# A change to a kernel

A Trainium2 kernel in Tile for eight cores. Each change is traced through the code before it is run; then its result is given, and at the end why.

## The inputs

From the reference program:

~~~python
D_MODEL = 1024
BATCH = 1
SEQ = 256
DEPTH = 2
CHUNK = 64
Q_BLOCK = 128
EPS = 1e-6
A_HEADS = 8
A_NOPE = 64
A_ROPE = 32
A_VDIM = 64
A_QLORA = 256
A_KVLORA = 128
ROPE_THETA = 10000.0
B_HEADS = 4
B_DIM = 64
POOL_WINDOWS = (2, 4, 8, 16)
POOL_CH = 64
A_WIDTH = A_HEADS * A_VDIM
B_WIDTH = B_HEADS * B_DIM
C_WIDTH = len(POOL_WINDOWS) * POOL_CH
D_MIX = A_WIDTH + B_WIDTH + C_WIDTH
A_IN = A_QLORA + A_KVLORA + A_ROPE
B_IN = 3 * B_WIDTH
D_IN = A_IN + B_IN + C_WIDTH
N_GROUPS = 4
EXPERTS_PER_GROUP = 8
TOP_K_INNER = 2
D_EXPERT = 256
kernel_name = 'hybrid_mla_stickbreak_pool_hmoe'
_drawn_inputs = setup_float32
def setup_float32(seed: int = 0) -> dict:
    key = jax.random.key(0)
    ks = jax.random.split(key, 20)
    L, D = DEPTH, D_MODEL
    def nrm(k, shape, fan_in):
        return jax.random.normal(k, shape, jnp.float32) * (fan_in ** -0.5)
    def gain(k, shape):
        return 1.0 + 0.02 * jax.random.normal(k, shape, jnp.float32)
    return {
        'x': jax.random.normal(ks[0], (BATCH, SEQ, D), jnp.float32),
        'norm1_g': gain(ks[1], (L, D)),
        'w_in': nrm(ks[2], (L, D, D_IN), D),
        'q_norm_g': gain(ks[3], (L, A_QLORA)),
        'w_uq': nrm(ks[4], (L, A_QLORA, A_HEADS * (A_NOPE + A_ROPE)), A_QLORA),
        'kv_norm_g': gain(ks[5], (L, A_KVLORA)),
        'w_ukv': nrm(ks[6], (L, A_KVLORA, A_HEADS * (A_NOPE + A_VDIM)), A_KVLORA),
        'pool_w': nrm(ks[7], (L, len(POOL_WINDOWS), POOL_CH, POOL_CH), POOL_CH),
        'pool_scale': gain(ks[8], (L, C_WIDTH)),
        'w_out': nrm(ks[9], (L, D_MIX, D), D_MIX),
        'norm2_g': gain(ks[10], (L, D)),
        'w_group': nrm(ks[11], (L, D, N_GROUPS), D),
        'b_group': 0.01 * jax.random.normal(ks[12], (L, N_GROUPS), jnp.float32),
        'w_expert': nrm(ks[13], (L, D, N_GROUPS * EXPERTS_PER_GROUP), D),
        'b_expert': 0.01 * jax.random.normal(ks[14], (L, N_GROUPS * EXPERTS_PER_GROUP), jnp.float32),
        'w_gate': nrm(ks[15], (L, N_GROUPS, EXPERTS_PER_GROUP, D, D_EXPERT), D),
        'w_up': nrm(ks[16], (L, N_GROUPS, EXPERTS_PER_GROUP, D, D_EXPERT), D),
        'w_down': nrm(ks[17], (L, N_GROUPS, EXPERTS_PER_GROUP, D_EXPERT, D), D_EXPERT),
        'final_g': gain(ks[18], (D,)),
    }
def setup_float32(seed=0):
    import zlib
    import numpy as np
    out = dict(_drawn_inputs(seed))
    spreads = {}
    factors = {'q_norm_g': 8.0, 'kv_norm_g': 2.823, 'b_group': 3.026, 'final_g': 8.481, 'b_expert': 3.218}
    for name, (base, spread) in spreads.items():
        noise = np.random.default_rng([zlib.crc32(name.encode()), seed]).standard_normal(out[name].shape)
        drawn = base * np.exp(spread * noise) if base else spread * noise
        out[name] = __import__('jax').numpy.asarray(drawn.astype(out[name].dtype))
    for name, factor in factors.items():
        out[name] = (out[name] * factor).astype(out[name].dtype)
    return out
def setup_inputs():
    return {k: jnp.asarray(v).astype(jnp.bfloat16) for k, v in setup_float32(0).items()}
~~~

## The kernel

This version passes the check below. Parts that the changes do not touch are left out, as marked.

~~~python
import numpy as np
import concourse.bass as bass
from concourse import mybir
BF = mybir.dt.bfloat16
F16 = mybir.dt.float16
F32 = mybir.dt.float32
U16 = mybir.dt.uint16
ALU = mybir.AluOpType
ACT = mybir.ActivationFunctionType
AX = mybir.AxisListType
ALLC = ("core_a", "core_b", "hbm")
# ... lines 12 to 17 stand in the diff
        "w_ukv": (None, None, ALLC),
        "w_out": (None, None, ALLC),
# ... lines 20 to 28 left out
for _n, _w in (("ident", 128), ("nident", 128), ("ident_big", 128), ("mneg", 128), ("lneg", 128), ("neg8", 128),
               ("utri", 128), ("ones", 128), ("iota1", 32)):
# ... lines 31 to 33 left out
def _consts():
    p = np.arange(128)[:, None]
    c = np.arange(128)[None, :]
    a = np.zeros((128, C16_W), np.float16)
    def put(n, v):
        a[:, C16[n][0]:C16[n][1]] = v
    put("ident", p == c)
    put("nident", -1.0 * (p == c))
    put("ident_big", BIG * (p == c))
# ... lines 43 to 51 stand in the diff
        t = np.arange(256)
        full = ((t[None, :] - t[:, None] >= 0) & (t[None, :] - t[:, None] < w)) / np.minimum(t + 1.0, w)[None, :]
        full = full - np.eye(256)
        wm[g, :, 0:256] = full[0:128]
        wm[g, :, 256:384] = full[128:256, 128:256]
    pos = np.arange(256, dtype=np.float32)
    inv = 10000.0 ** (-np.arange(0, 32, 2, dtype=np.float32) / 32)
    ang = inv[:, None] * pos[None, :]
    cos, sin = np.cos(ang), np.sin(ang)
# ... lines 61 to 67 stand in the diff
    mk[0, 0] = -BIG * (t < 64)
    mk[1, 0] = -BIG * ((t >= 128) & (t < 192))
    mk[0, 1] = BIG * ((t >= 64) & (t < 128))
    mk[1, 1] = BIG * (t >= 192)
    return a, es, wm, f32c, mk
def kernel(tc, ins, outs):
    nc = tc.nc
    a16, es_np, wm_np, f32_np, mk_np = _consts()
    cc_d = nc.inline_tensor(np.concatenate([a16.view(np.uint16), f32_np.view(np.uint16)], 1), name="cc")
    es_d = nc.inline_tensor(es_np, name="es")
# ... lines 78 to 80 left out
    idb_d = nc.inline_tensor(np.eye(128).astype(ml_dtypes.bfloat16), name="idb")
# ... lines 82 to 84 left out
    with tc.sbuf_pool(name="cst", bufs=1) as cp, tc.sbuf_pool(name="wk", bufs=1) as wk, tc.sbuf_pool(name="wp", bufs=6) as wp, \
# ... lines 86 to 89 left out
        def psB(shape=(128, 512), dt=F32):
            return ppb.tile(list(shape), dt, tag="psb", name="psb")
        x = ins["x"]
        xt = cp.tile([128, 2, 1024], BF, name="xt")
        xo = cp.tile([32, 1024], BF, name="xo")
        xsl = cp.tile([128, 2, 128], BF, name="xsl")
        idb = cp.tile([128, 128], BF, name="idb")
        cct = cp.tile([128, C16_W + 520], U16, name="cct")
        c16 = cct[:, 0:C16_W].bitcast(F16)
        cf = cct[:, C16_W:C16_W + 520].bitcast(F32)
        es = cp.tile([32, 1024], F16, name="es")
        rows1 = cp.tile([16, 128], BF, name="rows1")
        rows2 = cp.tile([32, 128], BF, name="rows2")
        rowsq = cp.tile([8, 128], BF, name="rowsq")
        wA = [cp.tile([128, 8, 672], BF, name=f"wA{l}") for l in range(2)]
        pid = nc.sync.partition_id()
        nc.scalar.dma_start(out=idb[:], in_=idb_d[:, :])
        nc.scalar.dma_start(out=rows1[:], in_=ins["norm1_g"].rearrange("l (k p) -> (l k) p", p=128))
        nc.sync.dma_start(out=xo[:], in_=x[0, bass.ds(nc.sync.snap(pid * 32), 32), :])
# ... lines 109 to 113 left out
        nc.scalar.preload_act_table_set("natural_log_exp_and_others")
        nc.scalar.dma_start(out=rowsq[0:4, :], in_=ins["q_norm_g"].rearrange("l (k p) -> (l k) p", p=128))
        nc.scalar.dma_start(out=rowsq[4:6, :], in_=ins["kv_norm_g"].rearrange("l (k p) -> (l k) p", p=128))
        warm = cp.tile([128, 512], BF, name="warm")
# ... lines 118 to 127 stand in the diff
        epst = {}
        for key, v in (("1", EPS), ("k", EPS * EPS), ("q", 96 * EPS * EPS), ("1024", 1024 * EPS)):
            epst[key] = cp.tile([128, 1], F32, name=f"eps{key}")
            nc.gpsimd.memset(epst[key][:], v)
        def keep_warm(n, after=None):
            pw_ = psB()
            for i in range(n):
# ... lines 135 to 140 stand in the diff
        wo = [cp.tile([128, 8, 128], BF, name=f"wo{l}") for l in range(2)]
        wr = [cp.tile([128, 36], BF, name=f"wr{l}") for l in range(2)]
        wrf = [cp.tile([128, 36], F32, name=f"wrf{l}") for l in range(2)]
        pw = [cp.tile([64, 32], BF, name=f"pw{l}") for l in range(2)]
        bias = cp.tile([128, 2, 36], BF, name="bias")
        wgu = [[None] * 4 for l in range(2)]
        wd = [cp.tile([128, 4, 2, 1024], BF, name=f"wd{l}") for l in range(2)]
        gbc = cp.tile([128, 128], BF, name="gbc")
        wmt = cp.tile([128, 384], F16, name="wmt")
        qk = [cp.tile([98, 2, 256], (F32, F16)[l], name=f"qk{l}") for l in range(2)]
# ... lines 151 to 157 left out
        def gate(n, behind):
            tc.add_manual_dep(bulk[n], behind.ins.name, SYNC, reason="bulk pacing behind an exchange")
        def load_attn(l):
# ... lines 161 to 164 left out
            for a, b in ((wA[l][:, :, 448:512], w[:, :, bass.ds(hb * 64 + 416, 64)]),
                         (wA[l][:, :, 512:576], w[:, :, bass.ds(hb * 64 + 672, 64)]),
                         (wA[l][:, :, 576:608], w[:, :, bass.ds(pid * 32 + 928, 32)]),
                         (wA[l][:, :, 608:672], w[:, :, bass.ds(hb * 64 + 1184, 64)])):
# ... lines 169 to 172 left out
        def load_small(l, eng):
            eng.dma_start(out=wuq[l][:, :, 0:96], in_=ins["w_uq"][l].rearrange("(k p) c -> p k c", p=128))
            eng.dma_start(out=wukv[l][:], in_=ins["w_ukv"][l])
        def swaps(l):
# ... lines 177 to 179 left out
            e.tensor_copy(wuq[l][:, :, 96:112], wuq[l][:, :, 80:96])
            e.tensor_copy(wuq[l][:, :, 112:128], wuq[l][:, :, 64:80])
        def load_small2(l, eng, eng2):
            nc.sync.dma_start(out=pw[l][:], in_=ins["pool_w"][l, bass.ds(hb, 1), :, bass.ds((pid % 2) * 32, 32)].rearrange("a c d -> (a c) d"))
# ... lines 184 to 187 left out
            eng2.dma_start(out=wr[l][:, 0:32], in_=ins["w_expert"][l])
            eng2.dma_start(out=wr[l][:, 32:36], in_=ins["w_group"][l])
# ... lines 190 to 210 left out
        nc.sync.dma_start(out=xsl[:], in_=x[0, :, bass.ds(nc.sync.snap(pid * 128), 128)].rearrange("(t p) d -> p t d", p=128))
        pq_(out=bias[:, :, 0:32], in_=ins["b_expert"][:, :].unsqueeze(0).broadcast_to([128, 2, 32]))
        pq_(out=bias[:, :, 32:36], in_=ins["b_group"][:, :].unsqueeze(0).broadcast_to([128, 2, 4]))
        pq_(out=es[:], in_=es_d[:, :])
# ... lines 215 to 219 left out
        nc.sync.dma_start(out=gbc[:], in_=ins["final_g"][bass.ds(nc.sync.snap(pid * 128), 128)].unsqueeze(0).broadcast_to([128, 128]))
        load_moe(1)
        def C(n, rows=128):
            return c16[0:rows, C16[n][0]:C16[n][1]]
        gp = ps((128, 1024), BF)
# ... lines 225 to 227 left out
        def act(o, i, f, **kw):
            return nc.scalar.activation(o, i, f, **kw)
        def rsq(o, i, key, scale=1.0, n=128):
            act(o, i, ACT.Ln, bias=epst[key][0:n, :], scale=scale)
            return act(o, o, ACT.Exp, scale=-0.5)
        xg = cp.tile([128, 8, 256], F16, name="xg0")
        x_all = cp.tile([128, 8, 2, 128], F16, name="x_all")
        nxt = cp.tile([128, 8, 256], F16, name="nxt")
        ssq_all = cp.tile([128, 8, 2], F32, name="ssq_all")
        PT = cp.tile([128, 8, 256], F16, name="PT")
        ssq = wk.tile([128, 2], F32, name="ssq")
        junk = PT[:, 0:4, :].rearrange("p r t -> p (r t)")
        def load_x(k2, e):
            tp = ps((128, 1024), BF)
            for t in range(2):
                for kk in range(2):
                    k = 2 * k2 + kk
                    nc.tensor.transpose(tp[:, kk * 256 + t * 128:kk * 256 + t * 128 + 128], xt[:, t, k * 128:(k + 1) * 128], idb[:])
            for kk in range(2):
                k = 2 * k2 + kk
                src = tp[:, kk * 256:kk * 256 + 256]
                if e == 0:
                    act(xg[:, k, :], src, ACT.Copy, scale=g1c[:, k:k + 1])
                else:
                    nc.vector.tensor_scalar_mul(xg[:, k, :], src, g1c[:, k:k + 1])
        def square_x(t):
            act(junk, xt[:, t, :], ACT.Square, accum_out=ssq[:, t:t + 1])
# ... lines 255 to 257 left out
        gsl = cp.tile([128, 4], F32, name="gsl")
        def prep_gains():
            gp2 = psB((128, 1024), BF)
            nc.tensor.transpose(gp2[:, 0:32], rows2[:], idb[0:32, 0:32])
# ... lines 262 to 272 stand in the diff
            nc.vector.tensor_scalar_mul(gcq[:, 0:4], gq_p[:, 0:4], 96 ** -0.5)
            nc.vector.tensor_copy(gcq[:, 4:6], gq_p[:, 4:6])
        xres = [cp.tile([128, 256], F32, name=f"xres{i}") for i in range(2)]
        xr16 = [cp.tile([128, 256], F16, name="xr16")] * 2
        every = cp.tile([128, 8, 256], F16, name="every")
        lg_all = cp.tile([128, 8, 74], F32, name="lg_all")
        rec = cp.tile([128, 8, 128], F16, name="rec")
        va = cp.tile([128, 2, 128], F16, name="va")
        lat = cp.tile([128, 8, 32], F16, name="lat")
        nc.gpsimd.memset(va[:], 1.0)
        nc.gpsimd.memset(lat[:], 0.0)
        def gather(dst, src, pat, how="repeat"):
            with tc.collective(replica_groups=G8, shared_outs=[dst], sems=1) as cc:
                (recv,) = cc.sems
# ... lines 287 to 295 stand in the diff
        for l in range(2):
# ... lines 297 to 314 stand in the diff
                i = 0
                for xx in parts:
                    for k in range(8):
                        nc.tensor.matmul(p[:, 0:256], wA[l][:, k, c0:c0 + 128], xx[:, k, :], start=(i == 0), stop=(i == n - 1))
                        i += 1
                return p
            qkl = qk[l]
            ch = wk.tile([128, 3, 256], F16, name="ch")
            sq = wk.tile([128, 3, 256], F16, name="sq")
            def latent(p, c):
                g = gcq[:, 4 + l:5 + l] if c == 2 else gcq[:, 2 * l + c:2 * l + c + 1]
                nc.vector.tensor_scalar_mul(ch[:, c, :], p[:, 0:256], g)
                act(sq[:, c, :], p[:, 0:256], ACT.Square, scale=0.25)
            one = (hi,)
            if l == 0:
                xoT = wk.tile([128, 8, 32], F32, name="xoT")
                xop = wk.tile([128, 2, 8, 32], F16, name="xop")
                sqo = wk.tile([128, 8, 32], BF, name="sqo")
                tpo = psB((128, 1024), BF)
                for k in range(8):
                    nc.tensor.transpose(tpo[:, k * 32:k * 32 + 32], xo[:, k * 128:k * 128 + 128], idb[0:32, 0:32])
                tpv = tpo[:, 0:256].rearrange("p (k t) -> p k t", k=8)
                nc.vector.tensor_tensor(xoT[:], tpv, g1c[:, 0:8].unsqueeze(2).broadcast_to([128, 8, 32]), ALU.mult)
# ... lines 338 to 343 stand in the diff
                r1 = wk.tile([128, 32], F32, name="r1")
                rsq(r1[:], px[:, 0:32], "1", scale=1.0 / 1024)
                cols = (256, 0, 128, 384)
                pl = psB()
                for h in range(2):
                    for j in range(4):
# ... lines 350 to 369 stand in the diff
                nc.vector.tensor_tensor(kr_t[:], ca[0:64, 3, :], cf[0:64, bass.ds(nc.vector.snap(pid_v * 32), 32)], ALU.mult)
                kr_f = wk.tile([32, 32], F32, name="kr_f")
                nc.vector.tensor_tensor(kr_f[:], kr_t[0:32, :], kr_t[32:64, :], ALU.add)
                nc.vector.tensor_copy(lat[0:32, 6, :], kr_f[:])
# ... lines 374 to 396 stand in the diff
                nc.tensor.matmul(z[:, 0:256], bqk[64:128, 1, 0:128], bqk[64:128, 0, 0:256], start=True, stop=False, skip_group_check=True)
                nc.tensor.matmul(z[:, 256:384], bqk[64:128, 1, 128:256], bqk[64:128, 0, 128:256], start=False, stop=False, skip_group_check=True)
                nc.tensor.matmul(z[:, 0:128], C("ident_big"), C("mneg"), start=False, stop=False, skip_group_check=True)
                nc.tensor.matmul(z[:, 256:384], C("ident_big"), C("mneg"), start=False, stop=True, skip_group_check=True)
            vu = wk.tile([128, 2, 96], F16, name="vu")
            def proj_vu():
                pvu = psB()
# ... lines 404 to 407 left out
                for t in range(2):
                    act(vu[:, t, :], pvu[:, t * 96:t * 96 + 96], ACT.Copy, scale=rt_tok[:, t:t + 1])
            csq = wk.tile([128, 256], F32, name="csq")
            if l == 0:
                p4 = proj(384, one)
                nc.vector.tensor_tensor(bqk[64:128, 0, :], p4[64:128, 0:256], rbc[64:128, :], ALU.mult)
                p5 = proj(512, one)
                nc.vector.tensor_tensor(bqk[64:128, 1, :], p5[0:64, 0:256], rbc[0:64, :], ALU.mult)
# ... lines 416 to 422 stand in the diff
                pv = ps()
                for t in range(2):
                    for e in range(4):
                        nc.tensor.matmul(pv[32 * e:32 * e + 32, t * 64:t * 64 + 64], la[:, 4 * t + e, 0, :], wukv[l][:, 64:128], start=True, stop=True,
                                         tile_position=(0, 32 * e))
                nc.vector.tensor_tensor(qkl[64:96, 1, :].rearrange("p (r t) -> p r t", r=8), la[0:32, :, 6, :], la[0:32, :, 7, :], ALU.add)
                nc.vector.tensor_tensor(csq[64:128, :], pq[64:128, 0:256], cf[64:128, 0:256], ALU.mult)
# ... lines 430 to 436 stand in the diff
                nc.tensor.matmul(pkb[0:64, 0:256], ec[:, 0, 0:64], dgef, start=False, stop=True)
                pk = psB()
# ... lines 439 to 450 stand in the diff
                nc.tensor.matmul(pqb[:, 0:256], ec[:, 1, :], dgef, start=False, stop=True)
                pq = ps()
                for c in range(2):
# ... lines 454 to 467 stand in the diff
            nc.tensor.matmul(sc[:, 128:384], qTl[:, 128:256], kTl[:, 0:256], start=True, stop=True)
# ... lines 469 to 474 stand in the diff
            az = wk.tile([128, 384], F16, name="az")
            act(ez[:], z[:, 0:384], ACT.Exp, scale=0.125)
            nc.vector.tensor_scalar_min(ez[:], ez[:], float(2.0 ** 60))
            act(lz[:], ez[:], ACT.Ln, bias=1.0)
            mx = wk.tile([128, 2], F32, name="mx")
            dgm = wk.tile([128, 2, 128], BF, name="dgm")
            for t in range(2):
                a, b = ((0, 128), (128, 384))[t]
                nc.vector.tensor_reduce(mx[:, t:t + 1], sc[:, a:b], AX.X, ALU.max)
                nc.vector.tensor_scalar_mul(dgm[:, t, :], C("nident"), mx[:, t:t + 1])
# ... lines 485 to 488 left out
            else:
                pv = ps()
                for t in range(2):
                    nc.tensor.matmul(pv[:, 128 + t:129 + t], sq[:, 2, t * 128:t * 128 + 128], C("ones")[:, 0:1], start=True, stop=False)
# ... lines 493 to 495 left out
                rsq(rk[:], pv[:, 128:130], "k", scale=0.125)
# ... lines 497 to 499 left out
            nc.tensor.matmul(sT[:, 0:256], onesbb[:], dgmf, start=False, stop=False, skip_group_check=True)
            nc.tensor.matmul(sT[:, 256:384], onesbb[:], dgmf[:, 128:256], start=False, stop=True, skip_group_check=True)
            pT = wk.tile([128, 384], F16, name="pT")
            act(pT[:], sT[:, 0:384], ACT.Exp)
            nc.vector.scalar_tensor_tensor(sp[:], z[:, 0:384], 0.125, lz[:], ALU.mult, ALU.max)
            nc.tensor.matmul(z[:, 0:256], C("lneg"), sp[:, 0:256], start=False, stop=False, skip_group_check=True)
            nc.tensor.matmul(z[:, 256:384], C("lneg"), sp[:, 256:384], start=False, stop=False, skip_group_check=True)
            nc.tensor.matmul(z[:, 128:256], C("neg8"), sp[:, 256:384], start=False, stop=True, skip_group_check=True)
            act(az[:], z[:, 0:384], ACT.Exp, scale=0.125)
            pd = psB()
            nc.tensor.matmul(pd[0:64, 0:256], vu[:, 0, 32:96], wmt[:, 0:256], start=True, stop=False)
            nc.tensor.matmul(pd[0:64, 128:256], vu[:, 1, 32:96], wmt[:, 256:384], start=False, stop=True)
            dT = wk.tile([64, 256], F16, name="dT")
            nc.vector.tensor_copy(dT[:], pd[0:64, 0:256])
            mixed = wk.tile([128, 256], F16, name="mixed")
# ... lines 515 to 519 left out
            pyc = psB()
            nc.tensor.matmul(pyc[0:32, 0:256], pw[l][:], dT[:], start=True, stop=True)
# ... lines 522 to 528 stand in the diff
            nc.vector.tensor_tensor(mixed[0:64, :], pya[0:64, 0:256], den[:], ALU.mult)
            nc.vector.tensor_scalar_mul(mixed[96:128, :], pyc[0:32, 0:256], gcol[0:32, R_PS + l:R_PS + l + 1])
            nc.vector.tensor_copy(mixed[64:96, :], pyb[0:32, 0:256])
            gather(every[:], mixed[:], "R p f -> S p R f")
            if l == 0:
                tpx = ps((128, 1024), BF)
# ... lines 535 to 538 left out
            prep_late(l)
            pT2 = ps()
# ... lines 541 to 547 stand in the diff
            act(sqx[:], xn[:], ACT.Square)
            plg = ps()
            for t in range(2):
                nc.tensor.matmul(plg[:, t * 37:t * 37 + 36], xn[:, t * 128:t * 128 + 128], wrf[l][:], start=True, stop=True)
            for t in range(2):
                nc.tensor.matmul(plg[:, t * 37 + 36:t * 37 + 37], sqx[:, t * 128:t * 128 + 128], onesb, start=True, stop=True)
# ... lines 554 to 556 left out
            pK = psB()
            for t in range(2):
# ... lines 559 to 565 stand in the diff
            ls = wk.tile([128, 2, 37], F32, name="ls")
# ... lines 567 to 613 stand in the diff
                for rr in range(4):
                    r = h * 4 + rr
                    for t in range(2):
# ... lines 617 to 670 stand in the diff
            hT = wk.tile([128, 2, 128], F16, name="hT")
            nc.vector.tensor_copy(hT[:].rearrange("p f s -> p (f s)"), ph[:, 0:256])
            ysl = wk.tile([128, 8, 128], F16, name="ysl")
            for hh in range(2):
                py = ps()
                for f in range(2):
                    for e in range(4):
                        last_dn = nc.tensor.matmul(py[32 * e:32 * e + 32, :], hT[:, f, 32 * e:32 * e + 32], wd[l][:, e, f, hh * 512:hh * 512 + 512],
                                         start=(f == 0), stop=(f == 1), tile_position=(0, 32 * e))
                dst = ysl[:, hh * 4:hh * 4 + 4, :].rearrange("p r d -> p (r d)")
                if hh == 0:
                    nc.vector.tensor_copy(dst, py[:])
                else:
# ... lines 684 to 691 stand in the diff
            s2 = wk.tile([128, 2], F32, name="s2")
            pxx = ps()
            if l == 0:
# ... lines 695 to 701 stand in the diff
                sqy = wk.tile([128, 256], BF, name="sqy")
                act(sqy[:], xm[:], ACT.Square)
                pq2 = ps()
                for t in range(2):
                    nc.tensor.matmul(pq2[:, t:t + 1], sqy[:, t * 128:t * 128 + 128], onesb, start=True, stop=True)
# ... lines 707 to 709 left out
            else:
                for t in range(2):
                    for r in range(8):
                        nc.tensor.matmul(pxx[:, t * 128:t * 128 + 128], PT[:, r, t * 128:t * 128 + 128], rec[:, r, :], start=(r == 0), stop=(r == 7))
                xf = wk.tile([128, 256], F32, name="xf")
                for t in range(2):
                    tsl = slice(t * 128, t * 128 + 128)
                    nc.vector.tensor_tensor(xf[:, tsl], pxx[:, tsl], xk[:, t, :], ALU.add)
                    nc.vector.tensor_tensor(pay[:, tsl], xf[:, tsl], gbc[:], ALU.mult)
                    act(junk[:, 0:128], xf[:, tsl], ACT.Square, accum_out=s2[:, t:t + 1])
            with tc.collective(replica_groups=G8, shared_outs=[nxt[:], ssq_all[:]], sems=2) as cc:
                c1, c2 = cc.sems
                i1 = cc.remote_dma_broadcast_einops(nxt[:], pay[:], remote_sem=c1, repeat="R p f -> S p R f")
                i2 = cc.remote_dma_broadcast_einops(ssq_all[:], s2[:], remote_sem=c2, repeat="R p f -> S p R f")
# ... lines 724 to 734 stand in the diff
        ob = xt
# ... lines 736 to 743 stand in the diff
~~~

## The check

Each version is built for the chip and then run in the instruction-level simulator with its race detector on. The run must end, and the outputs must be finite and agree with the reference within bounds. A version can fail by a data race, a semaphore race, a deadlock, NaN or inf, wrong values, a read of memory that it has not written, or a refusal by the build. The simulator fills memory that was never written with NaN and refuses most reads of bytes that still belong to an earlier tile. Tile gives a tile its slot at its first write; tiles of one tag take their slots in the order in which the code first writes them, while other ready work may be reordered; a deadlock over slots is found when the kernel is built.

## Change 1, to the kernel above

~~~diff
--- before.py
+++ after.py
@@ -12,6 +12,8 @@
 G8 = [list(range(8))]
 EPS = 1e-6
 BIG = 60000.0
+PB = 1024.0
+GB = 2.0 ** 60
 def input_shard_spec():
     return {
         "w_uq": (None, None, ALLC),
@@ -43,9 +45,9 @@
     put("mneg", -BIG * (p >= c))
     put("lneg", -8.0 * (p >= c))
     put("neg8", -8.0)
-    put("utri", p <= c)
+    put("utri", (p <= c) + PB * (p == c))
     put("ones", 1.0)
-    put("iota1", np.arange(1, 33)[None, :])
+    put("iota1", np.arange(1, 33)[None, :] + PB)
     es = ((np.arange(1024)[None, :] // 32) == np.arange(32)[:, None]).astype(np.float16)
     wm = np.zeros((4, 128, 384), np.float16)
     for g, w in enumerate((2, 4, 8, 16)):
@@ -61,7 +63,7 @@
     cs64 = np.concatenate([cos, cos, -sin, sin], 0)
     cs = np.concatenate([cs64, cs64], 0).astype(np.float32)
     slot = np.zeros((128, 4), np.float32)
-    slot[:, 0] = np.arange(128) % 32 + 1
+    slot[:, 0] = np.arange(128) % 32 + 1 + PB
     f32c = np.concatenate([cs, slot], 1).astype(np.float32)
     mk = np.zeros((2, 2, 256), np.float32)
     t = np.arange(256)
@@ -118,10 +120,13 @@
         nc.vector.memset(warm[:], 0.0)
         onesf = cp.tile([128, 128], F32, name="onesf")
         ec = cp.tile([128, 2, 128], BF, name="ec")
+        onesbb = cp.tile([128, 128], BF, name="onesbb")
+        onesb = onesbb[:, 0:1]
+        nc.vector.memset(onesbb[:], 1.0)
         nc.vector.memset(onesf[:], 1.0)
-        inv1 = cp.tile([128, 2, 128], F32, name="inv1")
-        nc.gpsimd.memset(inv1[:, 0], 1.0 / 128)
-        nc.gpsimd.memset(inv1[:, 1], 1.0 / 256)
+        inv1 = cp.tile([128, 2, 128], F16, name="inv1")
+        nc.vector.memset(inv1[:, 0], 1.0 / 128)
+        nc.vector.memset(inv1[:, 1], 1.0 / 256)
         nc.gpsimd.memset(ec[:, 0], EPS * 8 / 1024)
         nc.gpsimd.memset(ec[:, 1], EPS * 16 / 1024)
         nc.gpsimd.memset(rows2[:], 0.0)
@@ -135,6 +140,7 @@
                 m = nc.tensor.matmul(pw_[:], warm[:, 0:128], warm[:], start=True, stop=True)
         keep_warm(7)
         pid_v = nc.vector.partition_id()
+        pid_g = nc.gpsimd.partition_id()
         hb = nc.sync.snap(pid // 2)
         wuq = [cp.tile([128, 2, 128], BF, name=f"wuq{l}") for l in range(2)]
         wukv = [cp.tile([128, 128], BF, name=f"wukv{l}") for l in range(2)]
@@ -262,11 +268,13 @@
             nc.vector.tensor_copy(gcol[:], gp2[:, 0:32])
         def prep_late(l):
             if l == 0:
+                nc.vector.tensor_scalar_mul(bias[:, :, 32:36], bias[:, :, 32:36], GB)
                 nc.vector.tensor_scalar_mul(g2x[:], gcol[:, R_G2:R_G2 + 16], 32.0)
                 nc.vector.tensor_copy(gsl[:, 0:1], g1c[:, bass.ds(pid_v + 8, 1)])
                 nc.vector.tensor_copy(gsl[:, 1:2], gcol[:, bass.ds(pid_v + R_G2, 1)])
                 nc.vector.tensor_copy(gsl[:, 2:3], gcol[:, bass.ds(pid_v + (R_G2 + 8), 1)])
-            nc.vector.tensor_scalar(wrf[l][:], wr[l][:], gsl[:, 1 + l:2 + l], 32.0, ALU.mult, ALU.mult)
+            nc.vector.tensor_scalar(wrf[l][:, 0:32], wr[l][:, 0:32], gsl[:, 1 + l:2 + l], 32.0, ALU.mult, ALU.mult)
+            nc.vector.tensor_scalar(wrf[l][:, 32:36], wr[l][:, 32:36], gsl[:, 1 + l:2 + l], 32.0 * GB, ALU.mult, ALU.mult)
         def prep_gq():
             gq_p = psB((128, 1024), BF)
             nc.tensor.transpose(gq_p[:, 0:6], rowsq[0:6, :], idb[0:6, 0:6])
@@ -287,9 +295,6 @@
                 inc = cc.remote_dma_broadcast_einops(dst, src, remote_sem=recv, **{how: pat})
                 cc.wait_inc(recv, inc, acquire=[dst])
         ones1 = onesf[:, 0:1]
-        onesbb = cp.tile([128, 128], BF, name="onesbb")
-        onesb = onesbb[:, 0:1]
-        nc.gpsimd.memset(onesbb[:], 1.0)
         hi = xg
         lat_all = x_all[:].rearrange("p r t d -> p r (t d)")
         xcur = xres[0]
@@ -297,18 +302,22 @@
             dg = wk.tile([128, 2, 128], F32, name="dg")
             dge = wk.tile([128, 2, 128], BF, name="dge")
             dgef = dge[:].rearrange("p t c -> p (t c)")
+            pr_ = psB()
             rbc = wk.tile([128, 256], F32, name="rbc")
             rt_tok = wk.tile([128, 2], F32, name="rt_tok")
             csr = wk.tile([64, 256], F32, name="csr")
-            def norms():
+            def norms1():
                 for t in range(2):
                     nc.vector.tensor_scalar_mul(dg[:, t, :], idb[:], ssq[:, t:t + 1])
                 nc.gpsimd.tensor_copy(dge[:], dg[:])
-                pr_ = psB()
                 nc.tensor.matmul(pr_[:, 0:256], onesf[:], dg[:].rearrange("p t c -> p (t c)"), start=True, stop=True)
+            def norms2():
                 rsq(rbc[:], pr_[:, 0:256], "1", scale=1.0 / 1024)
                 nc.gpsimd.tensor_tensor(csr[:], cf[0:64, 0:256], rbc[0:64, :], ALU.mult)
                 rsq(rt_tok[:], ssq[:], "1", scale=1.0 / 1024)
+            def norms():
+                norms1()
+                norms2()
             def proj(c0, parts, p=None):
                 p = ps() if p is None else p
                 n = 8 * len(parts)
@@ -338,6 +347,7 @@
                 act(sqo[:], tpv, ACT.Square)
                 nc.vector.tensor_copy(xop[:, 0], xoT[:])
                 nc.vector.tensor_tensor(xop[:, 1], xoT[:], xop[:, 0], ALU.subtract)
+                keep_warm(3)
                 px = psB()
                 for k in range(8):
                     nc.tensor.matmul(px[:, 0:32], onesbb[:], sqo[:, k, :], start=(k == 0), stop=(k == 7))
@@ -350,20 +360,24 @@
                         for k in range(4 * h, 4 * h + 4):
                             nc.tensor.matmul(pl[:, j * 64:j * 64 + 64], wA[l][:, k, cols[j]:cols[j] + 128], xop[:, :, k, :],
                                              start=(j == 0 and k == 0), stop=(k == 7), skip_group_check=True)
+                keep_warm(2)
                 square_x(0)
+                square_x(1)
                 prep_gq()
                 plv = pl[:, 0:256].rearrange("p (j h t) -> p j h t", j=4, h=2)
                 ca = wk.tile([128, 4, 32], F32, name="ca")
-                cb = wk.tile([128, 4, 32], F32, name="cb")
-                nc.vector.tensor_copy(ca[:], plv[:, :, 0, :])
-                nc.vector.tensor_tensor(ca[:], plv[:, :, 1, :], ca[:], ALU.add)
-                nc.vector.tensor_tensor(ca[:], ca[:], r1[:].unsqueeze(1).broadcast_to([128, 4, 32]), ALU.mult)
+                cb = wk.tile([128, 4, 32], F16, name="cb")
+                cc1 = wk.tile([128, 4, 32], F32, name="cc1")
+                r1b = r1[:].unsqueeze(1).broadcast_to([128, 4, 32])
+                nc.vector.tensor_tensor(ca[:], plv[:, :, 0, :], r1b, ALU.mult)
+                nc.vector.tensor_tensor(cc1[:], plv[:, :, 1, :], r1b, ALU.mult)
+                nc.vector.tensor_tensor(ca[:], ca[:], cc1[:], ALU.add)
                 nc.vector.tensor_tensor(cb[:], ca[:], ca[:], ALU.mult)
-                load_x(0, 0)
                 pr2 = psB()
                 nc.tensor.matmul(pr2[:, 0:32], inv1[:, 0], cb[:, 0, :], start=True, stop=True)
                 for c in range(2):
                     nc.tensor.matmul(pr2[:, 32:96], inv1[:, 1], cb[:, 1 + c:2 + c, :].broadcast_to([128, 2, 32]), start=(c == 0), stop=(c == 1))
+                load_x(0, 0)
                 nc.vector.tensor_tensor(ca[:, 1:3, :], ca[:, 1:3, :], gcq[:, 0:2].unsqueeze(2).broadcast_to([128, 2, 32]), ALU.mult)
                 nc.vector.tensor_scalar_mul(ca[:, 0, :], ca[:, 0, :], gcq[:, 4:5])
                 kr_t = wk.tile([64, 32], F32, name="kr_t")
@@ -374,23 +388,18 @@
                 nc.vector.tensor_tensor(lat[0:32, 7, :], kr_f[:], lat[0:32, 6, :], ALU.subtract)
                 r2 = wk.tile([128, 3, 32], F32, name="r2")
                 rsq(r2[:].rearrange("p j t -> p (j t)"), pr2[:, 0:96], "1")
-                nc.vector.tensor_tensor(ca[:, 0:3, :], ca[:, 0:3, :], r2[:], ALU.mult)
-                nc.vector.tensor_copy(lat[:, 0:3, :], ca[:, 0:3, :])
-                nc.vector.tensor_tensor(lat[:, 3:6, :], ca[:, 0:3, :], lat[:, 0:3, :], ALU.subtract)
+                nc.vector.tensor_tensor(lat[:, 0:3, :], ca[:, 0:3, :], r2[:], ALU.mult)
+                nc.vector.tensor_tensor(cc1[:, 0:3, :], ca[:, 0:3, :], r2[:], ALU.mult)
+                nc.vector.tensor_tensor(lat[:, 3:6, :], cc1[:, 0:3, :], lat[:, 0:3, :], ALU.subtract)
                 gather(lat_all, lat[:].rearrange("p j t -> p (j t)"), "R p f -> S p R f")
                 load_x(1, 0)
                 load_x(2, 1)
                 load_x(3, 1)
-                square_x(1)
                 norms()
             else:
-                p = proj(256, one)
-                norms()
-                latent(p, 2)
-                p = proj(0, one)
-                latent(p, 0)
-                p = proj(128, one)
-                latent(p, 1)
+                latent(proj(256, one), 2)
+                latent(proj(0, one), 0)
+                norms1()
             bqk = wk.tile([128, 2, 256], F16, name="bqk")
             z = psB()
             def stick_scores():
@@ -416,7 +425,8 @@
                 la = lat_all.rearrange("p r (j t) -> p r j t", j=8)
                 pq = ps()
                 for i, (c, j) in enumerate(((0, 1), (1, 2), (0, 4), (1, 5))):
-                    nc.tensor.matmul(pq[:, 0:256], wuq[l][:, c, :], la[:, :, j, :], start=(i == 0), stop=(i == 3))
+                    m = nc.tensor.matmul(pq[:, 0:256], wuq[l][:, c, :], la[:, :, j, :], start=(i == 0), stop=(i == 3))
+                gate(0, m)
                 pk = ps()
                 for j in range(2):
                     nc.tensor.matmul(pk[0:64, 0:256], wukv[l][:, 0:64], la[:, :, 3 * j, :], start=(j == 0), stop=(j == 1))
@@ -430,7 +440,6 @@
                 nc.scalar.copy(qkl[0:64, 1, :], pk[0:64, 0:256])
                 nc.vector.tensor_tensor(qkl[64:96, 0, :], csq[64:96, :], csq[96:128, :], ALU.add)
                 nc.scalar.copy(qkl[0:64, 0, :], pq[0:64, 0:256])
-                stick_scores()
             else:
                 pkb = ps()
                 nc.tensor.matmul(pkb[0:64, 0:256], C("ones")[:, 0:64], sq[:, 2, :], start=True, stop=False)
@@ -439,12 +448,8 @@
                 nc.tensor.matmul(pk[0:64, 0:256], wukv[l][:, 0:64], ch[:, 2, :], start=True, stop=True)
                 rkb = wk.tile([64, 256], F32, name="rkb")
                 rsq(rkb[:], pkb[0:64, 0:256], "k", scale=0.125, n=64)
+                latent(proj(128, one), 1)
                 nc.vector.tensor_tensor(qkl[0:64, 1, :], pk[0:64, 0:256], rkb[:], ALU.mult)
-                p4 = proj(384, one)
-                tmpk = wk.tile([64, 256], F32, name="tmpk")
-                nc.vector.tensor_tensor(bqk[64:128, 0, :], p4[64:128, 0:256], rbc[64:128, :], ALU.mult)
-                nc.vector.tensor_tensor(tmpk[:], p4[0:64, 0:256], csr[:], ALU.mult)
-                nc.vector.tensor_tensor(qkl[64:96, 1, :], tmpk[0:32, :], tmpk[32:64, :], ALU.add)
                 pqb = ps()
                 for c in range(2):
                     nc.tensor.matmul(pqb[:, 0:256], C("ones"), sq[:, c, :], start=(c == 0), stop=False)
@@ -454,14 +459,19 @@
                     nc.tensor.matmul(pq[:, 0:256], wuq[l][:, c, :], ch[:, c, :], start=(c == 0), stop=(c == 1))
                 rqb = wk.tile([128, 256], F32, name="rqb")
                 rsq(rqb[:], pqb[:, 0:256], "k", scale=0.0625)
+                norms2()
                 tmpq = wk.tile([128, 256], F32, name="tmpq")
                 nc.vector.tensor_tensor(csq[64:128, :], cf[64:128, 0:256], pq[64:128, 0:256], ALU.mult)
+                nc.vector.tensor_tensor(tmpq[64:128, :], csq[64:128, :], rqb[64:128, :], ALU.mult)
                 nc.vector.tensor_tensor(qkl[0:64, 0, :], pq[0:64, 0:256], rqb[0:64, :], ALU.mult)
-                nc.vector.tensor_tensor(tmpq[64:128, :], csq[64:128, :], rqb[64:128, :], ALU.mult)
                 nc.vector.tensor_tensor(qkl[64:96, 0, :], tmpq[64:96, :], tmpq[96:128, :], ALU.add)
+                p4 = proj(384, one)
+                tmpk = wk.tile([64, 256], F32, name="tmpk")
+                nc.vector.tensor_tensor(tmpk[:], p4[0:64, 0:256], csr[:], ALU.mult)
+                nc.vector.tensor_tensor(bqk[64:128, 0, :], p4[64:128, 0:256], rbc[64:128, :], ALU.mult)
+                nc.vector.tensor_tensor(qkl[64:96, 1, :], tmpk[0:32, :], tmpk[32:64, :], ALU.add)
                 p5 = proj(512, one, psB())
                 nc.vector.tensor_tensor(bqk[64:128, 1, :], p5[0:64, 0:256], rbc[0:64, :], ALU.mult)
-                stick_scores()
             qTl, kTl = qkl[:, 0, :], qkl[:, 1, :]
             sc = ps()
             nc.tensor.matmul(sc[:, 0:128], qTl[:, 0:128], kTl[:, 0:128], start=True, stop=True)
@@ -469,6 +479,7 @@
             sT = ps()
             nc.tensor.matmul(sT[:, 0:256], kTl[:, 0:128], qTl[:, 0:256], start=True, stop=False, skip_group_check=True)
             nc.tensor.matmul(sT[:, 256:384], kTl[:, 128:256], qTl[:, 128:256], start=False, stop=False, skip_group_check=True)
+            stick_scores()
             ez = wk.tile([128, 384], F32, name="ez")
             lz = wk.tile([128, 384], F32, name="lz")
             sp = wk.tile([128, 384], F16, name="sp")
@@ -522,7 +533,7 @@
             pyb = psB()
             nc.tensor.matmul(pyb[0:32, 0:256], vu[:, 0, 0:32], az[:, 0:256], start=True, stop=False)
             last = nc.tensor.matmul(pyb[0:32, 128:256], vu[:, 1, 0:32], az[:, 256:384], start=False, stop=True)
-            keep_warm(8, last)
+            keep_warm(5)
             den = wk.tile([64, 256], F32, name="den")
             act(den[:], pya[64:128, 0:256], ACT.Ln)
             act(den[:], den[:], ACT.Exp, scale=-1.0)
@@ -541,7 +552,7 @@
             for r in range(8):
                 m = nc.tensor.matmul(pT2[:, 0:256], wo[l][:, r, :], every[:, r, :], start=(r == 0), stop=(r == 7))
                 if r == 0 and l == 0:
-                    gate(16, m)
+                    gate(14, m)
             xn = xres[1]
             nc.vector.tensor_tensor(xn[:], pT2[:, 0:256], xcur[:], ALU.add)
             sqx = wk.tile([128, 256], BF, name="sqx")
@@ -559,7 +570,7 @@
                 for r in range(8):
                     nc.tensor.matmul(pK[:, t * 128:t * 128 + 128], every[:, r, t * 128:t * 128 + 128], wo[l][:, r, :], start=(r == 0), stop=False)
                 last = nc.tensor.matmul(pK[:, t * 128:t * 128 + 128], xr16[l][:, t * 128:t * 128 + 128], C("ident"), start=False, stop=True)
-            keep_warm(14, last)
+            keep_warm(10)
             xk = wk.tile([128, 2, 128], F16, name="xk")
             nc.scalar.copy(xk[:].rearrange("p t d -> p (t d)"), pK[:, 0:256])
             gather(x_all[:].rearrange("p r t d -> p r (t d)"), xk[:].rearrange("p t d -> p (t d)"), "R p f -> S p R f")
@@ -567,47 +578,60 @@
             rt = wk.tile([128, 2], F32, name="rt")
             m = nc.vector.tensor_reduce(rt[:], lg_all[:, :, 36:74:37].rearrange("p r c -> p c r"), AX.X, ALU.add)
             if l == 0:
-                gate(20, m)
+                gate(18, m)
             rsq(rt[:], rt[:], "1024")
             nc.vector.tensor_reduce(ls[:].rearrange("p t c -> p (t c)"), lg_all[:].rearrange("p r c -> p c r"), AX.X, ALU.add)
             lg = wk.tile([128, 2, 36], F32, name="lg")
             gm = wk.tile([128, 2], F32, name="gm")
-            pen = wk.tile([128, 2, 4], F32, name="pen")
             elm = wk.tile([128, 2, 32], F32, name="elm")
             top = wk.tile([128, 2, 8], F32, name="top")
+            sel = wk.tile([128, 2, 32], F16, name="sel")
             for t in range(2):
                 nc.vector.scalar_tensor_tensor(lg[:, t, :], ls[:, t, 0:36], rt[:, t:t + 1], bias[:, l, :], ALU.mult, ALU.add)
-            nc.vector.tensor_reduce(gm[:], lg[:, :, 32:36], AX.X, ALU.max)
-            for t in range(2):
-                nc.vector.tensor_scalar(pen[:, t, :], lg[:, t, 32:36], gm[:, t:t + 1], -1e30, ALU.is_lt, ALU.mult)
-            nc.vector.tensor_tensor(elm[:].rearrange("p t (g e) -> p t g e", g=4), lg[:, :, 0:32].rearrange("p t (g e) -> p t g e", g=4),
-                                    pen[:].unsqueeze(3).broadcast_to([128, 2, 4, 8]), ALU.add)
+            for t in range(2):
+                nc.vector.tensor_reduce(gm[:, t:t + 1], lg[:, t, 32:36], AX.X, ALU.max)
+            for t in range(2):
+                nc.vector.scalar_tensor_tensor(elm[:, t, :].rearrange("p (g e) -> p g e", g=4), lg[:, t, 32:36].unsqueeze(2).broadcast_to([128, 4, 8]),
+                                               gm[:, t:t + 1], lg[:, t, 0:32].rearrange("p (g e) -> p g e", g=4), ALU.subtract, ALU.add)
             for t in range(2):
                 nc.vector.max(top[:, t, :], elm[:, t, :])
-            sel = wk.tile([128, 2, 32], F16, name="sel")
-            nc.vector.tensor_tensor(sel[:], elm[:], top[:, :, 1:2].broadcast_to([128, 2, 32]), ALU.is_ge)
+            for t in range(2):
+                nc.vector.tensor_scalar(sel[:, t, :], elm[:, t, :], top[:, t, 1:2], None, ALU.is_ge)
             pc = ps()
             nc.tensor.matmul(pc[:, 0:32], C("utri"), sel[:, 0, :], start=True, stop=True)
             nc.tensor.matmul(pc[:, 32:64], C("utri"), sel[:, 1, :], start=True, stop=False)
             nc.tensor.matmul(pc[:, 32:64], C("ones"), sel[:, 0, :], start=False, stop=True)
-            pos = wk.tile([128, 2, 32], F16, name="pos")
-            nc.vector.tensor_tensor(pos[:], pc[:, 0:64].rearrange("p (t e) -> p t e", t=2), sel[:], ALU.mult)
             P = wk.tile([128, 2, 4, 32], F16, name="P")
             for t in range(2):
-                nc.vector.tensor_tensor(P[:, t], pos[:, t, bass.ds(pid_v * 4, 4)].unsqueeze(2).broadcast_to([128, 4, 32]),
+                nc.vector.tensor_tensor(P[:, t], pc[:, bass.ds(nc.vector.snap(pid_v * 4 + 32 * t), 4)].unsqueeze(2).broadcast_to([128, 4, 32]),
                                         C("iota1").unsqueeze(1).broadcast_to([128, 4, 32]), ALU.is_equal)
             negm = wk.tile([128, 2, 2], F32, name="negm")
-            nc.vector.tensor_scalar_mul(negm[:, :, 0], top[:, :, 0], -1.0)
-            nc.vector.tensor_scalar_mul(negm[:, :, 1], gm[:], -1.0)
+            act(negm[:, :, 1], gm[:], ACT.Copy, scale=-1.0 / GB)
+            act(negm[:, :, 0], top[:, :, 0], ACT.Copy, scale=-1.0)
             ee = wk.tile([128, 2, 32], F32, name="ee")
             e2 = wk.tile([128, 2], F32, name="e2")
             ge = wk.tile([128, 2, 4], F32, name="ge")
             gs = wk.tile([128, 2], F32, name="gs")
             for t in range(2):
-                act(ge[:, t, :], lg[:, t, 32:36], ACT.Exp, bias=negm[:, t, 1:2], accum_out=gs[:, t:t + 1])
+                act(ge[:, t, :], lg[:, t, 32:36], ACT.Exp, bias=negm[:, t, 1:2], scale=1.0 / GB, accum_out=gs[:, t:t + 1])
+            for t in range(2):
+                act(e2[:, t:t + 1], top[:, t, 1:2], ACT.Exp, bias=negm[:, t, 0:1])
+            for t in range(2):
                 act(ee[:, t, :], elm[:, t, :], ACT.Exp, bias=negm[:, t, 0:1])
-                last_exp = act(e2[:, t:t + 1], top[:, t, 1:2], ACT.Exp, bias=negm[:, t, 0:1])
-            tl = nc.scalar.preload_act_table_set("silu_and_others")
+            pos = wk.tile([128, 2, 32], F16, name="pos")
+            act(pos[:], pc[:, 0:64].rearrange("p (t e) -> p t e", t=2), ACT.Copy)
+            nc.scalar.preload_act_table_set("silu_and_others")
+            wsum = wk.tile([128, 2], F32, name="wsum")
+            cmb = wk.tile([128, 2, 32], F32, name="cmb")
+            slr = wk.tile([128, 2, 6], BF, name="slr")
+            gp_ = nc.gpsimd
+            gp_.tensor_copy(slr[:, :, 0], rt[:])
+            gp_.tensor_tensor(slr[:, :, 1], rt[:], slr[:, :, 0], ALU.subtract)
+            gp_.tensor_scalar_add(wsum[:], e2[:], 1.0)
+            gp_.tensor_tensor(wsum[:], wsum[:], gs[:], ALU.mult)
+            gp_.tensor_tensor(cmb[:], ee[:], sel[:], ALU.mult)
+            for t in range(2):
+                gp_.tensor_scalar(slr[:, t, 2:6], cmb[:, t, bass.ds(gp_.snap(pid_g * 4), 4)], wsum[:, t:t + 1], None, ALU.divide)
             ts = wk.tile([128, 8, 128], F16, name="ts")
             for h in range(2):
                 pg = ps()
@@ -617,54 +641,39 @@
                         nc.tensor.matmul(pg[:, rr * 128:rr * 128 + 128], x_all[:, r, t, :], P[:, t].rearrange("p e s -> p (e s)"),
                                          start=(t == 0), stop=(t == 1))
                 gs4 = g2x[:, l * 8 + h * 4:l * 8 + h * 4 + 4]
-                if h == 0:
-                    nc.vector.tensor_tensor(ts[:, 0:4, :], pg[:].rearrange("p (r s) -> p r s", r=4),
-                                            gs4.unsqueeze(2).broadcast_to([128, 4, 128]), ALU.mult)
-                else:
-                    for rr in range(4):
-                        act(ts[:, 4 + rr, :], pg[:, rr * 128:rr * 128 + 128], ACT.Copy, scale=gs4[:, rr:rr + 1])
-            wsum = wk.tile([128, 2], F32, name="wsum")
-            nc.vector.scalar_tensor_tensor(wsum[:], e2[:], 1.0, gs[:], ALU.add, ALU.mult)
-            nc.vector.reciprocal(wsum[:], wsum[:])
-            cmb = wk.tile([128, 2, 32], F32, name="cmb")
-            for t in range(2):
-                nc.vector.scalar_tensor_tensor(cmb[:, t, :], ee[:, t, :], wsum[:, t:t + 1], sel[:, t, :], ALU.mult, ALU.mult)
-            slr = wk.tile([128, 2, 6], BF, name="slr")
-            for t in range(2):
-                nc.vector.tensor_copy(slr[:, t, 2:6], cmb[:, t, bass.ds(pid_v * 4, 4)])
-            nc.vector.tensor_copy(slr[:, :, 0], rt[:])
-            nc.vector.tensor_tensor(slr[:, :, 1], rt[:], slr[:, :, 0], ALU.subtract)
-            psl = psB()
-            for t in range(2):
-                nc.tensor.matmul(psl[:, 0:6], P[:, t].rearrange("p e s -> p (e s)"), slr[:, t, :], start=(t == 0), stop=(t == 1))
+                nc.vector.tensor_tensor(ts[:, h * 4:h * 4 + 4, :], pg[:].rearrange("p (r s) -> p r s", r=4),
+                                        gs4.unsqueeze(2).broadcast_to([128, 4, 128]), ALU.mult)
+            pp2 = psB((128, 1024), F16)
+            for t in range(2):
+                nc.tensor.transpose(pp2[0:32, t * 128:t * 128 + 128], pos[:, t, :], C("ident"))
+            posT = wk.tile([32, 256], F16, name="posT")
+            act(posT[:], pp2[0:32, 0:256], ACT.Copy)
+            def scat(r2):
+                pb = psB()
+                for rr in range(2):
+                    r = 2 * r2 + rr
+                    nc.tensor.matmul(pb[:, rr * 256:rr * 256 + 256], es[:, r * 128:r * 128 + 128], posT[:], start=True, stop=True)
+                nc.vector.tensor_scalar(PT[:, 2 * r2:2 * r2 + 2, :].rearrange("p r t -> p (r t)"), pb[:], cf[:, 256:257], None, ALU.is_equal)
+            scat(0)
             pgu = ps()
             for k in range(8):
                 for e in range(4):
                     last_gu = nc.tensor.matmul(pgu[32 * e:32 * e + 32, :], ts[:, k, 32 * e:32 * e + 32], wgu[l][e][:, k, :], start=(k == 0), stop=(k == 7),
                                      tile_position=(0, 32 * e))
+            psl = psB()
+            for t in range(2):
+                nc.tensor.matmul(psl[:, 0:6], P[:, t].rearrange("p e s -> p (e s)"), slr[:, t, :], start=(t == 0), stop=(t == 1))
             rslot = wk.tile([128, 2], F32, name="rslot")
             nc.vector.tensor_copy(rslot[:, 1:2], psl[:, 0:1])
             nc.vector.tensor_tensor(rslot[:, 0:1], rslot[:, 1:2], psl[:, 1:2], ALU.add)
+            sil = wk.tile([128, 256], F32, name="sil")
+            act(sil[:], pgu[:, 0:256], ACT.Silu, scale=rslot[:, 0:1])
+            nc.scalar.preload_act_table_set("natural_log_exp_and_others")
             cslot = wk.tile([128, 1], F32, name="cslot")
             for e in range(4):
                 nc.vector.tensor_tensor(cslot[32 * e:32 * e + 32, :], rslot[32 * e:32 * e + 32, 0:1], psl[32 * e:32 * e + 32, 2 + e:3 + e], ALU.mult)
-            pp2 = psB((128, 1024), F16)
-            for t in range(2):
-                tt = nc.tensor.transpose(pp2[0:32, t * 128:t * 128 + 128], pos[:, t, :], C("ident"))
-            posT = wk.tile([32, 256], F16, name="posT")
-            nc.vector.tensor_copy(posT[:], pp2[0:32, 0:256])
-            sil = wk.tile([128, 256], F32, name="sil")
-            si = act(sil[:], pgu[:, 0:256], ACT.Silu, scale=rslot[:, 0:1])
-            tl = nc.scalar.preload_act_table_set("natural_log_exp_and_others")
             hid = wk.tile([128, 256], F16, name="hid")
             nc.vector.scalar_tensor_tensor(hid[:], pgu[:, 256:512], cslot[:], sil[:], ALU.mult, ALU.mult)
-            def scat(r2, after=None):
-                pb = psB()
-                for rr in range(2):
-                    r = 2 * r2 + rr
-                    mm = nc.tensor.matmul(pb[:, rr * 256:rr * 256 + 256], es[:, r * 128:r * 128 + 128], posT[:], start=True, stop=True)
-                nc.vector.tensor_scalar(PT[:, 2 * r2:2 * r2 + 2, :].rearrange("p r t -> p (r t)"), pb[:], cf[:, 256:257], None, ALU.is_equal)
-            scat(0)
             ph = ps((128, 1024), F16)
             for f in range(2):
                 nc.tensor.transpose(ph[:, f * 128:f * 128 + 128], hid[:, f * 128:f * 128 + 128], C("ident"))
@@ -684,8 +693,8 @@
                     nc.scalar.copy(dst, py[:])
             gather(rec[:], ysl[:], "R p S f -> S p R f", how="rearrange")
             for r2 in range(1, 4):
-                scat(r2, last_dn)
-            keep_warm(4, last_dn)
+                scat(r2)
+            keep_warm(3)
             if l == 0:
                 swaps(1)
             pay = wk.tile([128, 256], F16, name="pay")
@@ -695,7 +704,7 @@
                 for r in range(8):
                     m = nc.tensor.matmul(pxx[:, 0:256], rec[:, r, :], PT[:, r, :], start=(r == 0), stop=(r == 7))
                     if r == 0:
-                        gate(38, m)
+                        gate(33, m)
                 xm = xres[0]
                 nc.vector.tensor_tensor(xm[:], pxx[:, 0:256], xn[:], ALU.add)
                 nc.vector.tensor_scalar_mul(pay[:], xm[:], gsl[:, 0:1])
@@ -724,11 +733,11 @@
                 cc.wait_inc(c1, i1, acquire=[nxt[:]])
                 cc.wait_inc(c2, i2, acquire=[ssq_all[:]])
             if l == 0:
-                keep_warm(7)
+                keep_warm(4)
             ssq = wk.tile([128, 2], F32, name="ssq")
             m = nc.vector.tensor_reduce(ssq[:], ssq_all[:].rearrange("p r t -> p t r"), AX.X, ALU.add)
             if l == 0:
-                gate(41, m)
+                gate(36, m)
             hi = nxt[:]
         rf = wk.tile([128, 2], F32, name="rf")
         rsq(rf[:], ssq[:], "1", scale=1.0 / 1024)
@@ -736,8 +745,5 @@
         for t in range(2):
             src = nxt[:, :, t * 128:t * 128 + 128]
             dst = ob[:, t, :].rearrange("p (r d) -> p r d", r=8)
-            if t == 0:
-                nc.vector.tensor_scalar_mul(dst, src, rf[:, t:t + 1])
-            else:
-                act(dst, src, ACT.Copy, scale=rf[:, t:t + 1])
+            nc.vector.tensor_scalar_mul(dst, src, rf[:, t:t + 1])
             (nc.sync, nc.scalar)[t].dma_start(out=out[0, t * 128:t * 128 + 128, :], in_=ob[:, t, :])
~~~

### Trace

1. The hunks in diff order.
   - Constants `PB` and `GB`. `utri`, `iota1` and the `slot` column gain 1024.
   - `onesbb` moves up. `inv1` becomes F16 and VectorE writes it. `pid_g` is added.
   - `prep_late` scales the group columns of `bias` and `wrf` by 2^60.
   - `norms` splits into `norms1`/`norms2`. `pr_` (tag psb) is named at the loop head.
   - Layer 0 latents: new `cc1`, `cb` in F16, extra `keep_warm`, `square_x(1)` earlier.
   - Layer 1 projections are reordered. `stick_scores` moves behind `sT`. `gate(0, m)` is added and other gate numbers change.
   - Router: new `elm`, `sel`, `P`, `pos`. The `slr` chain moves to GpSimd. `psl`, `pp2` and `scat(0)` move.
   - Some `keep_warm` calls lose `last`. The last scaling is VectorE only.

2. Slot arithmetic. With `(p <= c) + PB * (p == c)`, the entries are 0, 1 and 1025. F16 holds every integer up to 2048, so 1025 is exact. For t=0, token c gets count + 1024 when it is selected; an unselected one gets its count, at most 128. For t=1 the `ones` matmul adds up to 128 more, so a selected value is at most 1280 and an unselected one at most 256. `iota1` holds 1025 to 1056. Does a token that is not selected match? At most 256 against at least 1025: never. The dropped multiplication by `sel` is thus replaced.

3. The same on the return path. `pos` is F16 with integers at most 1280, exact; `posT` is its transpose; `es` picks one row per slot; `cf[:, 256:257]` is `p % 32 + 1 + PB`, 1025 to 1056. For r=0, p=0 the target is 1025, for p=31 it is 1056, and for p=32 it is 1025 again for the next expert. Gather and scatter agree.

4. `P` reads `pc[:, bass.ds(nc.vector.snap(pid_v * 4 + 32 * t), 4)]`. Core 0 gives columns 0 and 32, core 3 gives 12 and 44, core 7 gives 28 to 31 and 60 to 63, all inside the 64 columns written. Only one tensor input lies in PSUM; `iota1` is in SBUF. ScalarE now also reads `pc` for `pos`. Can the two collide in one bank? The Trainium skill says that even reads against reads raise the collision, but Tile serializes two engines on one bank within a tensor. No collision follows.

5. Group scaling. `wrf` is F32, `32.0 * GB` is 2^65, and powers of two keep the mantissa. `bias` is BF and its exponent range holds 2^60; both layers are scaled once, in `if l == 0`, before `lg` reads them. The copy from `plg` to the gather is left out, but `lg_all` is F32. With logits of order 1 to 100, `ls` stays near 1e21, finite.

6. `elm` is (lg_group - gm) + lg_expert. In the best group the first term is exactly 0, so the expert logit is unchanged. In another group, a difference of 0.1 becomes about -1e17, and even 1e-7 gives about -1e11. So the top two come from the best group, which has eight experts. Shapes are [128,4,8] for all three tensors; `gm[:, t:t+1]` is the scalar. `sel` compares F32 with an F32 scalar copied by `max`, exactly.

7. The softmaxes. `negm[:, :, 1]` is -gm/GB and the exponent uses `scale=1.0 / GB`, so the argument is the unscaled difference, 0 at the maximum, and `gs` is at least about 1. `ee` sees about -1e17 in other groups. Does that give NaN? ScalarE saturates there, and exp goes to 0. `wsum` is therefore positive and the divide is finite.

8. The GpSimd chain. Its operands `rt`, `e2`, `gs`, `ee`, `sel`, `slr`, `wsum` and `cmb` are all SBUF, so the engine's ban on PSUM is kept. `pid_g * 4` ends at 31. The Q7 cores do not order against each other, but Tile orders the accesses to these tiles. The Trainium skill does not say whether GpSimd takes `ALU.divide`; that remains a small open point. `slr` is complete (columns 0, 1, 2 to 5) before `psl`.

9. Layer 0 latents. `inv1` values 1/128 and 1/256 are exact in F16. `cb` holds squares of unit-scale values, a relative error near 2^-11, averaged over 128 or 256 rows: harmless. `ca` and `cc1` each take one PSUM and one SBUF input. `lat[:, 0:3]` is the rounded product, `cc1` the F32 product, `lat[:, 3:6]` the remainder, as before. `onesbb` is written before `px` reads it.

10. Layer 1 order. Who writes what `pkb` and `pqb` read? `dge` comes from `norms1`, ahead of `pkb`; `sq[:, 2]` and `sq[:, 0]` come from the first two `latent` calls; `sq[:, 1]` comes from `latent(proj(128, one), 1)`, ahead of `pqb`. `csr` and `rbc` come from `norms2`, ahead of `tmpk` and `bqk`. `rt_tok` is read only inside `proj_vu`; no call of it stands in the printed layer 1 lines before `norms2`.

11. Slots. `pr_` is first written in `norms1`, and one more psb tile, `pk`, is written before `norms2` reads `pr_`. That read takes no data from `pk`, and psb has three slots, so `pk` can take one while `pr_` keeps its own, and no cycle follows. In layer 0, `pl` is open while `keep_warm(2)` and `prep_gq` take psb tiles; the warm tile has no reader and frees itself. `z` now starts after `sT`; its readers come later and `bqk` is complete in both layers. The three psb tiles `pp2`, `pb`, `psl` each have readers that wait on nothing later.

12. The gates. `gate(0, m)` holds `bulk[0]` behind the query matmul. Could that matmul need `bulk[0]`? The list's filling is left out. The printed weight loads for it are `load_small`, plain `eng.dma_start` calls, and the name speaks of bulk data. `prep_late` now reads `bias` earlier than before, ahead of the gate on `bulk[14]`. The `pT2` matmul that opens that gate reads `every` and `wo`, not `bias`, so the printed lines form no cycle.

13. The remaining edits. `square_x(1)` shares `junk` with `square_x(0)` on ScalarE, and Tile orders the overwrite. `keep_warm` without `last` loses nothing, since its body never uses `after`, and nobody reads its matmuls. The last scaling writes all of `ob` on one engine.

14. The values keep their exactness and no printed line leaves a cycle or an unwritten read. The riskiest new access is the register-indexed PSUM read for `P`, shared with ScalarE; it is closed by the column bound and Tile's bank order. The unseen list behind `gate(0, m)` keeps some doubt. The forecast is that the version passes.

Verdict before the run: it passes the check (chance of passing: 81 in 100).

### Result

The version was refused by the build.

~~~text
AssertionError: tensor_scalar on nc.gpsimd: op0=divide and op1=bypass must each be one of bypass, add, subtract, mult, max, min, is_equal, is_gt, is_ge, is_le, is_lt, the Pool engine's TENSOR_SCALAR op set (neuron-cc: NCC_IXCG966 "Instruction engine check failed (Pool)"; a bit-vector op pair is a Vector-engine-only form there, NCC_IBIR766). not_equal and the bit-vector ops run on nc.vector.tensor_scalar; divide, pow, mod and abs_max on neither engine's tensor_scalar
~~~

## Trying a fix

The message refuses a `tensor_scalar` on `nc.gpsimd` whose op0 is divide and whose op1 is bypass. `gp_` is `nc.gpsimd`, and the change's line for `slr[:, t, 2:6]` passes `ALU.divide` with no second op, dividing `cmb` by `wsum[:, t:t + 1]`. Step 8 left this op open; the message settles it. The old code took `nc.vector.reciprocal` of `wsum` and multiplied. Moving the division to VectorE would not help, since the message bars divide on either engine's `tensor_scalar`. A repair can supply the inverse of `wsum` after its product with `gs`, and then multiply, which Pool's listed ops include. One reciprocal of the two columns on VectorE leaves the rest of the chain on GpSimd. The other printed GpSimd calls use add, subtract, mult, copies and memsets; no other printed line divides through an ALU op.

~~~diff
--- before.py
+++ after.py
@@ -630,7 +630,8 @@
             gp_.tensor_scalar_add(wsum[:], e2[:], 1.0)
             gp_.tensor_tensor(wsum[:], wsum[:], gs[:], ALU.mult)
+            nc.vector.reciprocal(wsum[:], wsum[:])
             gp_.tensor_tensor(cmb[:], ee[:], sel[:], ALU.mult)
             for t in range(2):
-                gp_.tensor_scalar(slr[:, t, 2:6], cmb[:, t, bass.ds(gp_.snap(pid_g * 4), 4)], wsum[:, t:t + 1], None, ALU.divide)
+                gp_.tensor_scalar(slr[:, t, 2:6], cmb[:, t, bass.ds(gp_.snap(pid_g * 4), 4)], wsum[:, t:t + 1], None, ALU.mult)
             ts = wk.tile([128, 8, 128], F16, name="ts")
             for h in range(2):
~~~

The refused op is gone: mult is on Pool's list, and VectorE's reciprocal served the same F32 tile before the change. `wsum` is at least about 1, so its inverse is finite. The new hop from GpSimd to VectorE and back follows accesses to `wsum` that Tile orders, and takes no tile or slot. The build stopped early, so a later fault, in the reordered slots or behind `gate(0, m)`, may still show; that is the main risk. Chance of passing: 80 in 100.

The patched version passed the check.

The build accepts mult, and the run, which was not on a chip, confirms the whole patched version, with the reordered slots and `gate(0, m)`. It does not test the two edits, the added reciprocal and the change to `ALU.mult`, separately. The patch cures the fault. It gives up a chain wholly on GpSimd: the final multiplication waits for a reciprocal on VectorE. Forming all of `wsum` on VectorE, as before the change, is another place to mend.

## Why change 1 failed

The deciding rule comes from the message alone: both operations of a Pool `tensor_scalar` must belong to the engine's TENSOR_SCALAR set. Operands, memory and order play no part. Before the change the weight was formed on VectorE, from a reciprocal of `wsum` and multiplications, so no such operation was requested on any engine.

On a chip. The build refuses this version, so no program exists and nothing reaches a chip.

The trace in hindsight. Step 8 went wrong. It reached the right call and left the legality of `ALU.divide` on GpSimd as "a small open point". The point was then dropped: step 14 names `gate(0, m)` as the remaining doubt and calls the indexed PSUM read the riskiest access. Its forecast of a pass was false for that reason. No line of the kernel as printed before the change uses that operation in a `tensor_scalar`.

The printed code gave a warning, though not the rule. The removed lines divide through `nc.vector.reciprocal` followed by multiplication, so the divide was new both as an operation and on its engine.

The order of `pp2`, `pb` and `psl` that step 11 cleared raised no fault in the patched version, which keeps those lines.

To carry over. When arithmetic moves from VectorE to GpSimd, check each operation of each moved `tensor_scalar` against the Pool engine's set; divide is in neither engine's `tensor_scalar`. An operation whose legality stays open deserves the main weight of the forecast.
